# A change to a kernel

A Trainium2 kernel in Tile. Each change is traced through the code before it is run; then its result is given, and at the end why.

## The inputs

From the reference program:

~~~python
D_MODEL = 1024
BATCH = 1
SEQ = 512
DEPTH = 1
POOL_WINDOWS = (2, 4, 8, 16)
POOL_GROUPS = len(POOL_WINDOWS)
POOL_GROUP_W = 128
POOL_W = POOL_GROUPS * POOL_GROUP_W
N_HEADS = 8
HEAD_DIM = 64
N_KV_GROUPS = 2
HEADS_PER_GROUP = N_HEADS // N_KV_GROUPS
ATTN_W = N_HEADS * HEAD_DIM
KV_W = N_KV_GROUPS * HEAD_DIM
N_KV_SLOTS = 6
N_NSA_BRANCHES = 3
CMP_BLOCK = 32
CMP_STRIDE = 16
CMP_HIDDEN = 128
SEL_BLOCK = 64
N_SELECT = 16
WINDOW = 512
QUERY_CHUNK = 16
ROPE_THETA = 500000.0
ROT_DIM = HEAD_DIM // 4
N_MERGE = 2
D_FF = 2816
CONV_WIDTH = 3
IN_W = POOL_W + ATTN_W + N_KV_SLOTS * KV_W + N_HEADS * N_NSA_BRANCHES + N_MERGE * D_MODEL
RMS_EPS = 1e-6
NEG_INF = -1e30
SEL_FORCE = 1e9
kernel_name = "hybrid_pool_nsa_convffn"
_drawn_inputs = setup_inputs
def setup_inputs(seed: int = 0) -> dict:
    key = jax.random.key(seed)
    ks = jax.random.split(key, 20)
    f32 = jnp.float32
    def nrm(k, shape, s):
        return jax.random.normal(k, shape, f32) * s
    x = jax.random.normal(ks[0], (BATCH, SEQ, D_MODEL), f32)
    offsets = jax.random.randint(ks[1], (BATCH, 1), 0, 4096, dtype=jnp.int32)
    positions = (jnp.arange(SEQ, dtype=jnp.int32)[None, :] + offsets).astype(jnp.int32)
    return {
        "x": x,
        "positions": positions,
        "mix_norm_g": 1.0 + nrm(ks[2], (DEPTH, D_MODEL), 0.05),
        "w_in": nrm(ks[3], (DEPTH, D_MODEL, IN_W), D_MODEL ** -0.5),
        "q_norm_g": 1.0 + nrm(ks[4], (DEPTH, HEAD_DIM), 0.05),
        "k_norm_g": 1.0 + nrm(ks[5], (DEPTH, 3, HEAD_DIM), 0.05),
        "cmp_pe": nrm(ks[6], (DEPTH, 2, CMP_BLOCK, HEAD_DIM), 0.1),
        "cmp_w1": nrm(ks[7], (DEPTH, 2, CMP_BLOCK, HEAD_DIM, CMP_HIDDEN), (CMP_BLOCK * HEAD_DIM) ** -0.5),
        "cmp_w2": nrm(ks[8], (DEPTH, 2, CMP_HIDDEN, HEAD_DIM), CMP_HIDDEN ** -0.5),
        "pool_w": nrm(ks[9], (DEPTH, POOL_GROUPS, POOL_GROUP_W, POOL_GROUP_W), POOL_GROUP_W ** -0.5),
        "pool_scale": 1.0 + nrm(ks[10], (DEPTH, POOL_W), 0.1),
        "w_pool_out": nrm(ks[11], (DEPTH, POOL_W, D_MODEL), POOL_W ** -0.5),
        "w_nsa_out": nrm(ks[12], (DEPTH, ATTN_W, D_MODEL), ATTN_W ** -0.5),
        "w_out": nrm(ks[13], (DEPTH, D_MODEL, D_MODEL), D_MODEL ** -0.5),
        "ffn_norm_g": 1.0 + nrm(ks[14], (DEPTH, D_MODEL), 0.05),
        "w_up": nrm(ks[15], (DEPTH, D_MODEL, 2 * D_FF), D_MODEL ** -0.5),
        "conv_w": nrm(ks[16], (DEPTH, CONV_WIDTH, D_FF), CONV_WIDTH ** -0.5),
        "conv_b": nrm(ks[17], (DEPTH, D_FF), 0.01),
        "w_down": nrm(ks[18], (DEPTH, D_FF, D_MODEL), D_FF ** -0.5),
    }
def setup_inputs(seed=0):
    import zlib
    import numpy as np
    out = dict(_drawn_inputs(seed))
    spreads = {}
    factors = {'q_norm_g': 8.0, 'k_norm_g': 8.0, 'cmp_pe': 4.043, 'conv_b': 8.0}
    for name, (base, spread) in spreads.items():
        noise = np.random.default_rng([zlib.crc32(name.encode()), seed]).standard_normal(out[name].shape)
        drawn = base * np.exp(spread * noise) if base else spread * noise
        out[name] = jnp.asarray(drawn.astype(out[name].dtype))
    for name, factor in factors.items():
        out[name] = (out[name] * factor).astype(out[name].dtype)
    return out
~~~

## The kernel

This version passes the check below. Parts that the changes do not touch are left out, as marked.

~~~python
import math
from contextlib import ExitStack, contextmanager
import concourse.bass as bass
import concourse.tile as tile
from concourse import mybir
from concourse._compat import with_exitstack
F32 = mybir.dt.float32
F32R = mybir.dt.float32r
I32 = mybir.dt.int32
AF = mybir.ActivationFunctionType
ALU = mybir.AluOpType
AX = mybir.AxisListType.X
P = 128
T = 512
NT = 4
D = 1024
KD = 8
H = 8
DH = 64
NB = 31
FF = 2816
KF = 22
EPS = 1e-6
BIG = 1e30
INV = [1.0, 0.1939227432012558, 0.03760603070259094, 0.007292664609849453,
       0.0014142135623842478, 0.00027424818836152554, 5.3182957344688475e-05,
       1.0313385246263351e-05]
MAGIC = 12582912.0
# ... lines 29 to 31 left out
PAR = {}
# ... lines 33 to 37 left out
NPAR = _o
CST = {}
# ... lines 40 to 43 left out
NCST = CST["mask"][0]
PAGES = 56
RINGS = {"wraw": 3, "whi": 3, "wlo": 3}
PLAIN = 3
DIRECT = (0, 1, 3)
GROUPS = (0, 3, 7, 11, 14)
AT = (3, 8, 12, 16)
FILL = {f: (0, 0, 0, 0) for f in range(22)}
FILL.update({f: (0, 1, 0, 0) for f in range(3, 22)})
FILL[3] = (0, 4, 0, 0)
FILL.update({f: (0, 1, 1, 0) for f in range(8, 17)})
FILL.update({20: (0, 0, 0, 0), 21: (0, 0, 0, 0)})
TRIES = 12
RESERVE = 3
BASE = 5.0
LEAD = 0.1
SWITCH = 0.02
RATE = 331000.0
LANDS = (1.0, 1.0, 1.5, 1.5, 2.0, 2.0)
EXTRA = 0.7
TRIALS = ((0.6, RATE, 0.0), (1.0, RATE, 1.5), (1.6, RATE, 0.5), (1.0, 0.9 * RATE, 1.0))
AHEAD = 2
def _span(x):
    ap = [list(v) for v in x.ap]
    row = ap[0][0] or 1
    p0, f0 = divmod(x.offset, row) if ap[0][1] > 1 else (0, x.offset)
    lo = hi = f0
    for st, n in ap[1:]:
        if st < 0:
            lo += st * (n - 1)
        else:
            hi += st * (n - 1)
    return p0, p0 + ap[0][1], lo, hi + 1
def _cols(x):
    n = 1
    for _, c in list(x.ap)[1:]:
        n *= c
    return n
class Op:
    __slots__ = ("i", "eng", "calls", "cost", "tail", "land", "deps", "succ", "allocs", "tiles", "stream", "left",
                 "ready", "start", "fin", "due", "hand", "port")
    def __init__(self, i, eng, stream):
        self.i, self.eng, self.stream = i, eng, stream
        self.calls, self.cost, self.tail, self.land = [], 0.0, 0.0, 0
        self.deps, self.succ, self.allocs, self.tiles = set(), [], [], set()
        self.due, self.port = 0.0, False
class Engine:
    def __init__(self, plan, name):
        self.plan, self.name = plan, name
    def __getattr__(self, method):
        def call(*a, **kw):
            self.plan.note(self.name, method, a, kw)
        return call
class Plan:
    OUT = ("out", "accum_out", "ap")
    FIFO = ("wraw", "whi", "wlo")
    def __init__(self, nc, found):
        self.found, self.made, self.slot = found, [], {}
        self.real = {"PE": nc.tensor, "ACT": nc.scalar, "DVE": nc.vector, "POOL": nc.gpsimd, "SP": nc.sync}
        self.engines = [Engine(self, n) for n in ("PE", "ACT", "DVE", "POOL", "SP")]
        self.ops, self.tag, self.writes, self.reads, self.users = [], {}, {}, {}, {}
        self.caps, self.rank, self.count, self.psum, self.early = {}, {}, {}, set(), {}
        self.fine = set()
        self.stream, self.open, self.after = "m", None, []
        self.span, self.lead, self.base = [0, 0], LEAD, BASE
    def tile(self, pool, shape, dt, name, tag, bufs, psum=False):
        if self.found:
            if tag not in self.caps:
                for i in range(bufs):
                    pool.tile(self.found[2][tag, i], dt, name=tag, tag="%s.%d" % (tag, i), bufs=1)
            at = self.found[1][len(self.made)]
            t = pool.tile(list(shape), dt, name=name, tag="%s.%d" % (tag, at), bufs=1)
        else:
            t = pool.tile(list(shape), dt, name=name, tag=tag, bufs=bufs)
        n = t.tensor.name
        self.made.append((n, list(shape)))
        self.tag[n] = tag
        self.caps[tag] = bufs
        self.users[n] = []
        self.rank[n] = self.count.get(tag, 0)
        self.count[tag] = self.rank[n] + 1
        if psum:
            self.psum.add(n)
        return t
    @contextmanager
    def on(self, stream):
        old, self.stream = self.stream, stream
        yield
        self.stream = old
    @contextmanager
    def unit(self):
        self.open = "new"
        yield
        self.open = None
    @contextmanager
    def behind(self, *ops):
        old, self.after = self.after, list(ops)
        yield
        self.after = old
    def last(self):
        return self.ops[-1]
    def note(self, eng, method, a, kw):
        if self.open is None or self.open == "new":
            op = Op(len(self.ops), eng, self.stream)
            op.deps.update(o.i for o in self.after)
            self.ops.append(op)
            if self.open == "new":
                self.open = op
            if method == "transpose":
                op.cost += SWITCH
        else:
            op = self.open
            assert op.eng == eng
        outs = [a[0]] if a else []
        outs += [v for k, v in kw.items() if k in self.OUT and v is not None]
        ins = [v for v in a[1:] if hasattr(v, "tensor")]
        ins += [v for k, v in kw.items() if k not in self.OUT and hasattr(v, "tensor")]
        op.calls.append((method, a, kw))
        cost, tail, land = self.price(eng, method, outs, ins, a, kw)
        op.cost += cost
        op.port |= eng == "POOL" and method[:6] == "tensor" or eng == "DVE" and not any(
            x.tensor.name in self.psum for x in ins)
        op.tail = tail
        op.land = max(op.land, land)
        if kw.get("accum_op") is not None:
            ins.append(outs[0])
        for x, w in [(x, False) for x in ins] + [(x, True) for x in outs]:
            n = x.tensor.name
            if n not in self.tag:
                continue
            r = (0, 999, 0, 1 << 30) if n in self.psum and n not in self.fine else _span(x)
            past = list(self.writes.get(n, ()))
            if w:
                past += self.reads.get(n, ())
            for o, q in past:
                if o is not op and r[0] < q[1] and q[0] < r[1] and r[2] < q[3] and q[2] < r[3]:
                    op.deps.add(o.i)
            (self.writes if w else self.reads).setdefault(n, []).append((op, r))
            if not self.users[n]:
                op.allocs.append(n)
            if op not in self.users[n][-1:]:
                self.users[n].append(op)
    def price(self, eng, method, outs, ins, a, kw):
        n = max(_cols(x) for x in outs + ins)
        if method == "dma_start":
            x = outs[0]
            size = x.ap[0][1] * _cols(x) * 4 if hasattr(x, "ap") else 0
            return (0.87 if eng == "POOL" else 0.45), 0.0, size * (1.75 if kw.get("accum_op") is not None else 1.0)
        if eng == "PE":
            n = _cols(a[2])
            c = max(n / 2250.0 + (0.005 if n < 300 else 0.0), 0.109)
            return c * (2 if method == "matmul" and a[1].dtype == F32 else 1), 0.17, 0
        if eng == "ACT":
            c = 0.19 + n * 0.000835
            if any(_cols(x) == 1 for x in ins):
                c += 0.09
            if kw.get("accum_out") is not None:
                c += 0.19
            if a[2] in (AF.Sin,):
                c += 1.28
            return c, 0.0, 0
        if eng == "DVE":
            wide = [x for x in ins if _cols(x) > 1]
            if method == "tensor_tensor_reduce":
                return 0.24 + n * 0.00105, 0.0, 0
            if len(wide) > 1 or method == "tensor_reduce" or any(x.tensor.name in self.psum for x in wide):
                return 0.15 + n * (0.00105 if method != "scalar_tensor_tensor" else 0.00114), 0.0, 0
            return 0.2 + n * 0.00054, 0.0, 0
        if method == "memset":
            return 0.1 + n * 0.0008, 0.0, 0
        return 0.12 + n * 0.0023, 0.0, 0
    def run(self, key, reserve, land, rate=RATE, extra=EXTRA, fixed=None):
        ops = self.ops
        ahead = 0 if fixed else AHEAD
        engs = ("PE", "ACT", "DVE", "POOL", "SP")
        free = {t: [(0.0, "", i) for i in range(c)] for t, c in self.caps.items()}
        slot = self.slot if fixed else {}
        nxt = {t: 0 for t in self.FIFO}
        left = {n: len(u) for n, u in self.users.items()}
        clock = dict.fromkeys(engs, 0.0)
        port, now, line = [0.0, ""], [0.0], [0]
        queue = {e: [] for e in engs}
        count = dict.fromkeys(engs, 0)
        pool = {e: [] for e in engs}
        heads = {}
        for o in ops:
            o.left, o.ready, o.start, o.hand = len(o.deps), 0.0, None, []
            if o.eng == "PE":
                heads.setdefault(o.stream, []).append(o)
            elif not o.left:
                pool[o.eng].append(o)
        at = dict.fromkeys(heads, 0)
        done = {"m": 0.0, "f": 0.0}
        total = {s: sum(o.cost for o in l if s == "f" or self.span[0] <= o.i <= self.span[1]) for s, l in heads.items()}
        order = []
        def finish(o):
            for n in o.tiles:
                left[n] -= 1
                if not left[n]:
                    free[self.tag[n]].append((max(u.fin for u in self.users[n]) + 0.06, n, slot[n][1]))
            for s in o.succ:
                s.left -= 1
                s.ready = max(s.ready, o.start + o.cost if s.eng == o.eng and not o.land else o.fin + 0.06)
                if not s.left and s.eng != "PE":
                    pool[s.eng].append(s)
        def settle(limit):
            while True:
                act = [l for l in queue.values() if l and l[0][0] <= now[0]]
                t = min((l[0][0] for l in queue.values() if l and l[0][0] > now[0]), default=1e18)
                head = None
                if act:
                    l = min(act, key=lambda l: l[0][1])
                    if now[0] + l[0][1] * len(act) <= t:
                        t, head = now[0] + l[0][1] * len(act), l
                if t > limit:
                    return False
                for l in act:
                    l[0][1] -= (t - now[0]) / len(act)
                now[0] = t
                if head:
                    o = head.pop(0)[2]
                    o.fin = t + land + (extra if o.eng == "POOL" else 0.0)
                    finish(o)
                    return True
        def when(o):
            t, seen = o.ready, {}
            for n in o.allocs:
                g = self.tag[n]
                seen[g] = k = seen.get(g, 0) + 1
                f = free[g]
                if fixed:
                    past = [x[0] for x in f if x[1:] == slot[n]]
                    if not past:
                        return None
                    t = max(t, past[0])
                    continue
                if g in nxt and self.rank[n] != nxt[g] or n in self.early and self.early[n] != line[0]:
                    return None
                if len(f) < k + (0 if g != "pg" else ahead if n in self.early else reserve if o.stream == "f" else 0):
                    return None
                t = max(t, min(f)[0] if k == 1 else sorted(f)[k - 1][0])
            return max(t, clock[o.eng], port[0] if o.port and o.eng != port[1] else 0.0)
        def pick(e):
            if fixed:
                o = fixed[e][count[e]] if count[e] < len(fixed[e]) else None
                w = None if o is None or o.left else when(o)
                return None if w is None else (w, o)
            if e == "PE":
                best = None
                for s, l in heads.items():
                    if at[s] < len(l) and not l[at[s]].left:
                        w = when(l[at[s]])
                        if w is not None:
                            first = (done["m"] <= min(done["f"] + self.lead, 0.999)) == (s == "m")
                            w2 = max(w - 0.1, clock[e]) if first else w + 1e-6
                            if best is None or w2 < best[0]:
                                best = (w2, w, l[at[s]])
                return best and (best[1], best[2])
            c = [(when(o), o) for o in pool[e]]
            c = [x for x in c if x[0] is not None]
            if not c:
                return None
            m = min(x[0] for x in c)
            return min(((key[o.i], w, o.i, o) for w, o in c if w <= m + 0.12))[1::2]
        dirty = dict.fromkeys(engs, True)
        while len(order) < len(ops):
            best = None
            for e in engs:
                p = pick(e)
                if p and (best is None or p[0] < best[0]):
                    best = p
            if settle(best[0] if best else 1e17):
                continue
            if best is None:
                raise RuntimeError("no order found: %d of %d" % (len(order), len(ops)))
            w, o = best
            o.start = w
            clock[o.eng] = w + o.cost
            if o.port:
                port[:] = [w + o.cost, o.eng]
            o.fin = w + o.cost + o.tail
            if o.land:
                queue[o.eng].append([w + o.cost + 0.7, o.land / rate, o])
            count[o.eng] += 1
            if o.eng == "PE":
                at[o.stream] += 1
                if o.stream == "f" or self.span[0] <= o.i <= self.span[1]:
                    done[o.stream] += o.cost / total[o.stream]
            else:
                pool[o.eng].remove(o)
            for n in o.allocs:
                g = self.tag[n]
                f = free[g]
                past = [x for x in f if x[1:] == slot[n]][0] if fixed else min(f)
                slot[n] = past[1:]
                f.remove(past)
                for u in self.users.get(past[1], ()):
                    u.hand.append(o)
                if g in nxt:
                    nxt[g] += 1
                if n in self.early:
                    line[0] += 1
            order.append(o)
            if not o.land:
                finish(o)
        settle(1e17)
        while settle(1e17):
            pass
        self.slot = slot
        return order, max(clock.values())
    def dues(self, order):
        lost, end, due = 0.0, 0.0, {}
        for o in order:
            if o.eng == "PE":
                lost += max(0.0, o.start - end)
                end = o.start + o.cost
                due[o.i] = o.start - lost + self.base
        for o in reversed(order):
            d = due.get(o.i, 1e9)
            for s in o.succ + o.hand:
                d = min(d, s.due - 0.06 - (o.fin - o.start))
            o.due = d
    def search(self, tries, reserve):
        for n, u in self.users.items():
            for o in u:
                o.tiles.add(n)
        for o in self.ops:
            for d in o.deps:
                self.ops[d].succ.append(o)
        key = [float(o.i) for o in self.ops]
        best = None
        for i in range(tries):
            order, _ = self.run(key, reserve, LANDS[i % len(LANDS)])
            self.dues(order)
            key = [o.due for o in self.ops]
            fixed = {e: [o for o in order if o.eng == e] for e in ("PE", "ACT", "DVE", "POOL", "SP")}
            spans = sum(self.run(key, 0, *trial, fixed)[1] for trial in TRIALS)
            if best is None or spans < best[0]:
                best = (spans, [o.i for o in order], self.slot)
        size, at = {}, {n: x[1] for n, x in best[2].items()}
        for n, shape in self.made:
            home = self.tag[n], at.get(n, 0)
            if math.prod(shape) > math.prod(size.get(home, [0])):
                size[home] = shape
        for g, c in self.caps.items():
            for i in range(c):
                size.setdefault((g, i), size[g, 0])
        return best[1], [at.get(n, 0) for n, _ in self.made], size
    def emit(self):
        for i in self.found[0]:
            o = self.ops[i]
            for method, a, kw in o.calls:
                getattr(self.real[o.eng], method)(*a, **kw)
@with_exitstack
def hybrid_layer(ctx: ExitStack, tc: tile.TileContext, found, first, xT, pos, par, cst, poolw, w1, wa, wb, wf,
# ... lines 399 to 401 left out
    PE, ACT, DVE, POOL, SP = pl.engines
    sb = ctx.enter_context(tc.tile_pool(name="sb", bufs=1))
    ps = ctx.enter_context(tc.tile_pool(name="ps", bufs=1, space=bass.MemoryType.PSUM, reuse_waits="tile"))
    dr = ctx.enter_context(tc.tile_pool(name="dr", bufs=1, space=bass.MemoryType.DRAM))
    ctx.enter_context(tc.manual_schedule())
    def f32(ap):
        return ap.bitcast(F32)
    def page(name, shape=(P, T), dt=F32):
        return pl.tile(sb, shape, dt, name, "pg", PAGES)
    def soon(name, dt=F32):
        t = page(name, dt=dt)
        pl.early[t.tensor.name] = len(pl.early)
        return t
    def keep(name, shape, dt=F32, bufs=1):
        return pl.tile(sb, shape, dt, name, "t_" + name, bufs)
    def bank(tag, shape=(P, T)):
        return pl.tile(ps, shape, F32, tag, tag, {"mm": 2, "tr": 3, "av": 1, "sc": 1}[tag], psum=True)
    def split(dst_hi, dst_lo, src, scale=None):
        if scale is None:
            ACT.activation(dst_hi, src, AF.Copy)
            DVE.tensor_sub(dst_lo, src, f32(dst_hi))
        else:
            ACT.activation(dst_hi, src, AF.Copy, scale=scale)
            DVE.scalar_tensor_tensor(dst_lo, src, scale, f32(dst_hi), op0=ALU.mult, op1=ALU.subtract)
    def split_by_dma(hi, lo, x):
        ACT.activation(lo, x, AF.Copy, scale=-1.0)
        POOL.dma_start(lo, x, accum_op=ALU.add)
        ACT.activation(hi, x, AF.Copy)
    def ring(name, dt=F32):
        return pl.tile(sb, (P, 1024), dt, name, name, RINGS[name])
# ... lines 432 to 445 left out
    def flat(ap):
        return ap.rearrange("p k n -> p (k n)")
    def mm3(pt, wh, wl, xh, xl, k0, k1, koff=0, nk=None, first=0):
        nk = k1 if nk is None else nk
        for k in range(k0, k1):
            c = slice((k - koff) * P, (k - koff + 1) * P)
            with pl.unit():
                PE.matmul(pt, wh[:, c], xh[k], start=(k == first), stop=False)
                PE.matmul(pt, wh[:, c], xl[k], start=False, stop=False)
                PE.matmul(pt, wl[:, c], xh[k], start=False, stop=(k == nk - 1))
    def rsqrt(dst, v, tmp):
        y, a = dst, tmp
        DVE.tensor_copy(a, v.bitcast(I32))
        DVE.tensor_scalar(y.bitcast(I32), a, -0.5, 1597463007.0, op0=ALU.mult, op1=ALU.add)
        for _ in range(3):
            DVE.scalar_tensor_tensor(a, y, -0.5, y, op0=ALU.mult, op1=ALU.mult)
            DVE.tensor_mul(a, a, v)
            DVE.scalar_tensor_tensor(y, a, 1.5, y, op0=ALU.add, op1=ALU.mult)
# ... lines 464 to 469 left out
    def C(n):
        return cs[:, CST[n][0]:CST[n][1]]
    def R(n):
        return pr[:, PAR[n][0]:PAR[n][1]]
# ... lines 474 to 481 left out
    x0 = pl.tile(sb, (P, 8 + T), F32, "x0", "ptc", 1)
    mixg = x0[:, 0:8]
    POOL.memset(ones, 1.0)
    HALF = T // 2
# ... lines 486 to 496 left out
    def load_x(k):
        xr[k] = page("xr") if k else x0[:, 8:]
        if k:
            SP.dma_start(xr[k], xT[k])
    def round_a(k):
        wh, wl = wak[k]
        for a, b, s, e in ((xh, wh, k == 0, False), (xl, wh, False, False), (xh, wl, False, k == KD - 1)):
            for t in range(NT):
                st = a[k][:, t * P:(t + 1) * P]
                with pl.unit():
                    PE.matmul(psq[t], st, b[:, 0:512], start=s, stop=e)
                    PE.matmul(pskt[:, t // 2, t % 2], st, b[:, 512:768], start=s and t % 2 == 0, stop=e,
                              skip_group_check=True)
    def square_x(k):
        if k == 0:
            ACT.activation(acc, xr[k], AF.Square)
        else:
            sq = page("sq")
            ACT.activation(sq, xr[k], AF.Square)
            DVE.tensor_add(acc, acc, sq)
    rb = keep("rb", (P, T))
    def norm_rstd(acc_tile, dst, tag):
        pt = bank(tag)
        with pl.unit():
            for t in range(NT):
                PE.matmul(pt[:, t:t + 1], acc_tile[:, t * P:(t + 1) * P], ones[:, 0:1], start=True, stop=True)
        v = page("nrv", (P, 2, NT))
        DVE.tensor_scalar(v[:, 0], pt[:, 0:NT], 1.0 / D, EPS, op0=ALU.mult, op1=ALU.add)
        rsqrt(dst, v[:, 0], v[:, 1])
    def bcast_rstd(col, dst, tag):
        dg = page("diag", (P, NT, P))
        for t in range(NT):
            DVE.tensor_scalar_mul(dg[:, t], ident, col[:, t:t + 1])
        pt = bank(tag)
        with pl.unit():
            for t in range(NT):
                PE.matmul(pt[:, t * P:(t + 1) * P], ones, dg[:, t], start=True, stop=True)
        ACT.activation(dst, pt, AF.Copy)
    small = page("small", (P, 6, 48))
    load_x(0)
    for k in range(KD):
# ... lines 538 to 543 left out
        else:
            raw, wak[0] = ring("wraw"), (ring("whi", F32R), ring("wlo", F32R))
            for c in (slice(0, 512), slice(512, 768)):
                SP.dma_start(raw[:, c], wa[0][:, c])
                DVE.tensor_copy(wak[0][0][:, c], raw[:, c])
            cast = pl.last()
            for c in (slice(0, HALF), slice(HALF, T)):
                ACT.activation(xh[0][:, c], xr[0][:, c], AF.Copy, scale=mixg[:, 0:1])
# ... lines 552 to 569 left out
    A, KQ, KH, KL = (ang[:, i] for i in range(4))
# ... lines 571 to 609 left out
    for c, (k0, k1) in enumerate(((0, 3), (3, 6), (6, 8))):
        raw = ring("wraw")
        SP.dma_start(raw[:, :(k1 - k0) * 280], flat(wb[:, k0:k1]))
        for j in range(k1 - k0):
            home = ("pp", 10) if len(bw) < 5 else ("pt", 6)
            hi, lo = (pl.tile(sb, (P, 280), F32R, n, home[0], home[1]) for n in ("bh", "bl"))
# ... lines 616 to 640 left out
    def rope_on(x, tmp, idx, n):
        np_ = x.shape[0]
        ct = rope[:np_, 0, idx].rearrange("p a b -> p (a b)")
        for o, i in ((0, 1), (1, 0)):
            DVE.tensor_mul(tmp[:, :, o * 8:(o + 1) * 8], x[:, :, i * 8:(i + 1) * 8],
                           rope[:np_, 1, idx, o][:, None, :].to_broadcast([np_, n, 8]))
        DVE.tensor_mul(x[:, :, 0:16], x[:, :, 0:16], ct[:, None, :].to_broadcast([np_, n, 16]))
        DVE.tensor_add(x[:, :, 0:16], x[:, :, 0:16], tmp)
    def rope_qk(t):
        x, y = qp[t], kp[t]
        DVE.tensor_mul(x[:, :, 0:16], x[:, :, 0:16], gq[:, None, :].to_broadcast([P, 8, 16]))
        y4 = y.rearrange("p (b g) d -> p b g d", b=2)
        DVE.tensor_mul(y4, y4, gkv[:, 1:3][:, :, None, :].to_broadcast([P, 2, 2, DH]))
        tmp = page("rt", (P, 12, 16))
        rope_on(x, tmp[:, 0:8], t, 8)
        rope_on(y, tmp[:, 8:12], t, 4)
# ... lines 657 to 662 left out
    QT, KT = {}, {}
    def halves_of(dst, c, src):
        o = 64 - c
        ACT.activation(dst[c:c + 64], src, AF.Copy)
        DVE.tensor_sub(dst[o:o + 64], src, f32(dst[c:c + 64]))
# ... lines 668 to 695 left out
    def feature(i, hi, lo):
        wh, wl = weights(flat(wf[i]), 1024)
        pt = bank("mm")
        mm3(pt, wh, wl, hi, lo, 0, KD)
        return pt
    KC = {}
    gpy, thn = [None] * 8, [None] * 8
    tdr = [pl.tile(dr, (P, T), F32, "tdr", "tdr", 8) for _ in range(8)]
    gdr = [pl.tile(dr, (P, T), F32, "gdr", "gdr", 8) for _ in range(8)]
# ... lines 705 to 707 left out
    with pl.on("f"):
        for i in range(2):
# ... lines 710 to 715 left out
            for a in range(2):
# ... lines 717 to 719 left out
                KC[i, a] = pl.tile(sb, (P, 8, 2, 64), F32R, "kcs", ("ptc", "t_cst")[a], 1)
# ... lines 721 to 738 left out
        def gate(lst, f, base):
            pt = feature(base + f, xh, xl)
            lst[f] = page("th")
            DVE.tensor_mul(lst[f], pt, rb)
            ACT.activation(lst[f], lst[f], AF.Tanh, scale=0.5)
            if lst is thn:
                SP.dma_start(tdr[f], thn[f])
        def mix(gi):
            hi, lo = pooled[gi]
            pt = bank("mm")
            with pl.unit():
                PE.matmul(pt, pwh[:, gi], hi, start=True, stop=False)
                PE.matmul(pt, pwh[:, gi], lo, start=False, stop=False)
                PE.matmul(pt, pwl[:, gi], hi, start=False, stop=True)
            yh_, yl_ = page("yph", dt=F32R), page("ypl", dt=F32R)
            split(yh_, yl_, pt, pscale[:, gi:gi + 1])
            yph.append(yh_)
            ypl.append(yl_)
        def pool_out(c):
            wh, wl = weights(wpo[c].rearrange("p a k n -> p (a k n)"), 1024)
            for f in (2 * c, 2 * c + 1):
                o = (f % 2) * 512
                pt = bank("mm")
                mm3(pt, wh[:, o:o + 512], wl[:, o:o + 512], yph, ypl, 0, 4)
                DVE.scalar_tensor_tensor(gpy[f], gpy[f], 1.0, pt, op0=ALU.add, op1=ALU.mult)
                SP.dma_start(gdr[f], gpy[f])
# ... lines 765 to 799 left out
    for i in range(2):
        w1s = []
        for j in range(4):
            w1t = pl.tile(sb, (P, T), F32, "w1", "pp", 10)
# ... lines 804 to 830 left out
    def compress_out(i):
        pk = bank("tr")
        PE.matmul(pk[0:64, 0:64], chid[i].rearrange("p g n -> p (g n)"), w2[:, i], start=True, stop=True)
        return pk
    pk = compress_out(0)
# ... lines 836 to 844 left out
    rope_on(x, keep("kct", (64, 1, 24))[:, :, :16], 4, 1)
    ks = keep("kcsp", (64, 2, 2, DH), F32R)
    kx = x.to_broadcast([64, 2, DH])
    split(ks[:, 0], ks[:, 1], kx)
    pk = compress_out(1)
    vst = keep("vst", (P, 2, 2, P), F32R)
# ... lines 851 to 861 left out
    def compress_kt():
        pt = bank("tr")
        with pl.unit():
            for s in range(2):
                PE.transpose(pt[:, s * 64:(s + 1) * 64], f32(ks[:, s].rearrange("p a d -> p (a d)")),
                             ident[0:64, 0:64])
        ACT.activation(kcm_.rearrange("p g s n -> p s g n"), pt[:, 0:128].rearrange("p (s g n) -> p s g n", s=2, g=2), AF.Copy)
    cps, cst_ = {}, {}
    PTc = {g: pl.tile(sb, (P, 2, T), F32R, "ptc", "ptc", 1) for g in range(2)}
    def cmp_scores(g, r):
# ... lines 872 to 875 left out
        with pl.unit():
            for t in range(NT):
                for k in range(2):
                    PE.matmul(pt[:, t, k].rearrange("p s n -> p (s n)"), QT[r, t][:, 2 * g + k],
                              kcm_[:, g].rearrange("p s n -> p (s n)"), start=(t == 0 and k == 0),
                              stop=(t == NT - 1 and k == 1), skip_group_check=True)
        er = e[:, 8 * r:8 * r + 8].rearrange("p (t k) n -> p t k n", k=2)
        DVE.tensor_add(er, pt[:, :, :, 0], C("cmask").rearrange("p (t n) -> p t n", t=NT)[:, :, None]
# ... lines 884 to 898 left out
    def cmp_transpose(g):
        pts = [bank("tr", (P, NT, P)) for _ in range(2)]
        st = cst_[g].rearrange("p (r t k) a n -> p r t (k a n)", r=2, t=NT)
        with pl.unit():
            for r in range(2):
                for i in range(NT):
                    PE.transpose(pts[r][:, i], f32(st[:, r, i]), ident)
        for r in range(2):
            ACT.activation(PTc[g][:, r], pts[r].rearrange("p a b -> p (a b)"), AF.Copy)
# ... lines 908 to 910 left out
    def scores(h, i):
# ... lines 912 to 921 left out
        if n > 2:
            pp = [pl.tile(sb, (P, T), F32, "pp", "pp", 10)[:, :n * P].rearrange("p (j k) -> p j k", k=P) for _ in range(2)]
        else:
            x = pl.tile(sb, (P, T), F32, "pp", "pp", 10).rearrange("p (b j k) -> p b j k", b=2, k=P)
            pp = [x[:, b, :n] for b in range(2)]
        for b in range(2):
            DVE.tensor_tensor_reduce(out=pp[b], in0=pt[:, 0:n, b], in1=mask[:, NT - n:NT], scale=1.0,
                                     scalar=3.0e38, op0=ALU.add, op1=ALU.min, accum_out=sm[:, 0, b:b + 1])
        for b in range(2):
            ACT.activation(pp[b], pp[b], AF.Exp, bias=sm[:, 0, b:b + 1], scale=-1.0,
                           accum_out=sm[:, 1, b:b + 1])
        DVE.reciprocal(sm[:, 2], sm[:, 1])
        for b in range(2):
# ... lines 935 to 937 left out
    BLOCKS = (((0, 0), (0, 1), (0, 2), (0, 3)), ((1, 1), (1, 2), (1, 3)),
              (None, (3, 3), (2, 2), (2, 3)))
    PZ = [[page("pz", dt=F32R) for _ in range(2)] for _ in range(2)]
# ... lines 941 to 944 left out
    def transposes(h, *parts):
# ... lines 946 to 952 left out
        for (b, r), pt in zip(parts, pts):
            hi, lo = PZ[b] if r == 2 else (pl.tile(sb, (P, T), F32R, "pt", "pt", 6) for _ in range(2))
# ... lines 955 to 958 left out
    def av(h, b):
# ... lines 960 to 965 left out
        if b == 1:
            PE.matmul(o, vst[:, g, h // 2 % 2], PTc[g][:, h % 2], start=False, stop=False)
            parts = parts[::-1]
        for r, s, j, t0 in parts:
            n = 512 - t0
            v = vv[j][:, 2 * b + g]
            def low():
                PE.matmul(o[:, t0:], v.rearrange("p a d -> p (a d)"), lo[r][:, s:s + n], start=False, stop=False)
            if b == 1:
                low()
            PE.matmul(o[:, t0:], v.rearrange("p a d -> p (a d)"), hi[r][:, s:s + n],
                      start=(b == 0 and j == 0), stop=(b == 1 and j == 0))
            if b == 0:
                low()
    def av_out(h):
        o = po[h]
        c = h % 2
        tmp = keep("ot", (64, T))
        if c == 0:
            Oraw[h // 2] = keep("oraw", (P, T))
        x = Oraw[h // 2]
        ACT.activation(tmp[0:64], o[64:128], AF.Copy)
        DVE.tensor_add(x[c * 64:(c + 1) * 64], o[0:64], tmp[0:64])
        if c == 1:
            split(Oh[h // 2], Ol[h // 2], x)
# ... lines 991 to 999 left out
    extra[4, 0] = lambda: cmp_transpose(1)
    extra.update({(1, 2 + 4 * r): (lambda r=r: cmp_scores(1, r)) for r in range(2)})
    extra[2, 4] = lambda: cmp_softmax(1)
    for h in range(H):
        def nxt(i):
            if h + 1 < H:
                scores(h + 1, i)
        steps = (lambda: nxt(3), lambda: transposes(h, (0, 0), (0, 1), (0, 2)), lambda: nxt(2), lambda: None,
                 lambda: nxt(1), lambda: transposes(h, (1, 0), (1, 1), (1, 2)),
                 lambda: av(h, 0), lambda: nxt(0), lambda: av(h, 1), lambda: av_out(h))
        for si, step in enumerate(steps):
            step()
            if (h, si) in extra:
                extra[h, si]()
    tail = pl.last()
    pl.span[1] = tail.i
    turn = [0]
    def any_bank():
        turn[0] += 1
        return bank(("mm", "tr", "tr", "mm", "tr", "av")[turn[0] % 6])
    H2 = T // 2
    LO, HI = slice(0, H2), slice(H2, T)
    def sums_of(b1, b2):
        ta, tb = page("ta"), page("tb")
        DVE.tensor_sub(ta[:, :H2], b1[:, :H2], b1[:, H2:])
        DVE.scalar_tensor_tensor(ta[:, H2:], ta[:, :H2], -1.0, b2[:, H2:], op0=ALU.mult, op1=ALU.subtract)
        DVE.tensor_sub(tb[:, :H2], b2[:, H2:], b1[:, H2:])
        DVE.scalar_tensor_tensor(tb[:, H2:], ta[:, H2:], -1.0, b2[:, :H2], op0=ALU.mult, op1=ALU.subtract)
        return ta, tb
    def back(x):
        n = x.ap[1][1]
        return bass.AP(tensor=x.tensor, offset=x.offset + n - 1, ap=[list(x.ap[0]), [-1, n]])
    def product(bank_, a, b, k0, nk=4):
        ah, al = a
        bh, bl = b
        for k in range(nk):
            c = slice(k * P, (k + 1) * P)
            with pl.unit():
                for j, (w, x) in enumerate(((ah, bh), (ah, bl), (al, bh))):
                    PE.matmul(back(bank_[:, :H2]), w[:, c], back(x(k)), start=k0 and k == 0 and j == 0,
                              stop=k == nk - 1 and j == 2, skip_group_check=True)
    def raws(w, row, first, second, when):
        r1, r2 = soon("r1")[:, :w], soon("r2")[:, :w]
        with pl.behind(*when):
            SP.dma_start(r1, first)
            SP.dma_start(r2, second)
        return w, row, r1, r2
    def raws_of(i):
        if i < KF:
            return raws(512, flat(wup[i, 0]), flat(wup[i, 1, :, 0:4]), flat(wup[i, 1, :, 4:8]), begun[-1:])
        i -= KF
        if i < 4:
            return raws(512, flat(wdz[2 * i]), flat(wdz[2 * i + 1, :, 0:4]), flat(wdz[2 * i + 1, :, 4:8]), begun[-1:])
    ahead = []
    def seven(i, pre=False):
        if not ahead:
            ahead.append(raws_of(i))
        w, row, r1, r2 = ahead.pop()
        if pre:
            rl, rh = soon("ra"), soon("rb")
# ... lines 1060 to 1067 left out
        def pair():
            return soon("sh", F32R)[:, :w], soon("sl", F32R)[:, :w]
        def summed(x):
            lo, hi = soon("sl", F32R)[:, :w], soon("sh", F32R)[:, :w]
            split_by_dma(hi, lo, x)
            return hi, lo
# ... lines 1074 to 1080 left out
            a11, a12 = (tuple(q[:, i * w:(i + 1) * w] for q in a1) for i in range(2))
        s3 = soon("s3")[:, :w]
        DVE.tensor_add(s3, rl, r1)
        h5 = summed(r2)
        DVE.tensor_add(r1, r1, r2)
        h3 = summed(s3)
        DVE.tensor_add(rl, rl, r1)
        h1 = summed(r1)
        h2 = pair()
        split(*h2, rl)
        DVE.tensor_add(rh, rh, rl)
        h4 = summed(rh)
        return [a11, a12, h1, h2, h3, h4, h5]
    def seven_into(o0, o1, w, mv, nk, done, last):
        a11, a12, h1, h2, h3, h4, h5 = w
        bx, by = any_bank(), any_bank()
        def add(o, half, b, c):
            (DVE.tensor_add if c > 0 else DVE.tensor_sub)(o[:, half], o[:, half], b[:, :H2])
        product(bx, a11, mv(0, 0), True, nk)
        ACT.activation(by[:, :H2], bx[:, :H2], AF.Copy)
        if last:
            last()
        def rest():
            bq = any_bank()
            product(bq, h1, mv(2, 0), True, nk)
            add(o1, HI, bq, -1)
            product(by, h2, mv(2, 1), False, nk)
            add(o0, HI, by, 1)
            product(bx, a12, mv(1, 0), False, nk)
            add(o0, LO, bx, 1)
            done(0, LO)
            product(by, h3, mv(3, 0), False, nk)
            add(o1, HI, by, -1)
            done(1, HI)
            product(bq, h4, mv(1, 1), False, nk)
            add(o0, HI, bq, 1)
            done(0, HI)
            def end():
                product(by, h5, mv(3, 1), False, nk)
                add(o1, LO, by, -1)
                done(1, LO)
            return end
        return rest()
    mh, ml, nots = [None] * KD, [None] * KD, []
    for c in (0, 2, 1, 3):
        wh, wl = weights(wno[c].rearrange("p a k n -> p (a k n)"), 1024, "v")
        for f in (2 * c, 2 * c + 1):
            o = (f % 2) * 512
            pt = any_bank()
            mm3(pt, wh[:, o:o + 512], wl[:, o:o + 512], Oh, Ol, 0, 4)
            nots.append(pl.last())
            m = page("tn")
            with pl.behind(tail):
# ... lines 1134 to 1146 left out
    def take(f):
        gh[f], gl[f] = page("gh", dt=F32R), page("gl", dt=F32R)
        split(gh[f], gl[f], x2[f], ffng[:, f:f + 1])
        if f:
            sq = page("sq")
            ACT.activation(sq, x2[f], AF.Square)
            DVE.tensor_add(acc, acc, sq)
        else:
            ACT.activation(acc, x2[f], AF.Square)
    begun, pre = [], {}
    for p in range(4):
        if p == 2:
            begun.append(tail)
            pre[PLAIN] = seven(PLAIN, True)
        for f in (p, p + 4):
            x2[f] = pl.tile(sb, (P, T), F32, "x2", "pp", 10)
# ... lines 1163 to 1166 left out
            mm3(pt, wh, wl, mh, ml, 0, KD)
            tail = pl.last()
            DVE.scalar_tensor_tensor(x2[f], pt, 0.5, x2[f], op0=ALU.mult, op1=ALU.add)
            take(f)
# ... lines 1171 to 1175 left out
    tt, t2 = ([x[:, 0], x[:, 1], y] for x, y in
              ((pl.tile(sb, (P, 2, T), F32R, "th", n, 1), pl.tile(sb, (P, T), F32R, "th", "t_" + m, 1))
               for n, m in (("ptc", "vst"), ("t_cst", "mask"))))
    tt.append(page("th", dt=F32R))
    t3 = [pl.tile(sb, (P, T), F32R, n, "t_" + n, 1) for n in ("oraw", "ot")]
    b11 = [[pl.tile(sb, (P, T), F32R, "nh", "pt", 6) for _ in range(2)] for _ in range(2)]
    def halves(k):
# ... lines 1183 to 1188 left out
        nh[k + 4] = pl.tile(sb, (P, T), F32R, "nh", "pt", 6) if k < 2 else page("nh", dt=F32R)
        nl[k + 4] = pl.tile(sb, (P, T), F32R, "nl", "pp", 10) if k < 2 else page("nl", dt=F32R)
        split_by_dma(nh[k + 4], nl[k + 4], u[1])
        for i, x in enumerate(sums_of(*u)):
            th[k, i] = tt[k] if i == 0 else t2[k] if k < 3 else t3[0]
            tl[k, i] = page("tl", dt=F32R) if k or i else t3[1]
            (split_by_dma if i else split)(th[k, i], tl[k, i], x)
    def conv(f, g, pg):
        t = page("ft")
        ACT.activation(t, pg, AF.Identity, scale=convw[:, f, 2:3], bias=convb[:, f:f + 1])
        DVE.scalar_tensor_tensor(t[:, 1:], g[:, :T - 1], convw[:, f, 1:2], t[:, 1:], op0=ALU.mult, op1=ALU.add)
        DVE.scalar_tensor_tensor(t[:, 2:], g[:, :T - 2], convw[:, f, 0:1], t[:, 2:], op0=ALU.mult, op1=ALU.add)
        ACT.activation(t, t, AF.Silu)
        return t
    zh, zl, ylast = {}, {}, {}
    LAST = GROUPS[-1]
    def split_y(f, y):
        ylast[f] = y
        if f >= LAST and f % 2 == 0:
            q = page("yq", dt=F32R)
            yh[f], yl[f] = q[:, LO], q[:, HI]
            split(yh[f], yl[f], y[:, LO])
            return
# ... lines 1212 to 1218 left out
    def movy(i, half):
        c = slice(half * H2, (half + 1) * H2)
        if i < 2:
            return tuple((lambda k, q=q: q[LAST + 2 * k + i][:, c]) for q in (yh, yl))
        return tuple((lambda k, q=q: q[k, i - 2][:, c]) for q in (zh, zl))
    def up_plain(f):
        pts = []
        for s in range(2):
            wh, wl = weights(flat(wup[f, s]), 1024, "v" if f in DIRECT else "d")
            pt = any_bank()
            if f == 0 and s == 1:
                mm3(pt, wh, wl, gh, gl, 0, 5, nk=KD)
                bcast_rstd(rstd2, rb, "tr")
            mm3(pt, wh, wl, gh, gl, 5 if f == 0 and s == 1 else 0, KD)
            pts.append(pt)
            if s == 0:
                begun.append(pl.last())
            if f == 0 and s == 0:
                norm_rstd(acc, rstd2, "tr")
        pg, pv = pts
# ... lines 1239 to 1244 left out
    def mov(i, half):
        if i == 0:
            return (lambda k: nh[k]), (lambda k: nl[k])
        if i == 1:
            return tuple((lambda k, q=q: q[k + 4][:, half * H2:(half + 1) * H2]) for q in (nh, nl))
        return tuple((lambda k, q=q: q[k, i - 2][:, half * H2:(half + 1) * H2]) for q in (th, tl))
    held, fills = [], []
    def finish():
        while held:
            held.pop(0)()
    def fill(n, free=False):
        for _ in range(n):
            if fills:
                fills.pop(0)(free)
    def dn_group(g):
# ... lines 1260 to 1262 left out
        def load(c):
            box[c] = weights(wdn[c, :, 2 * P * a0:2 * P * a1], 2 * n * P, "v")
        def part(pt, c, a, k0, k1):
            wh, wl = box[c]
            s = slice(a * n * P, (a + 1) * n * P)
            mm3(pt, wh[:, s], wl[:, s], yh, yl, a0 + k0, a0 + k1, koff=a0, nk=a1, first=a0)
        def one(c, a, free):
            if a == 0:
                load(c)
            pt = any_bank() if free else bank("sc", (P, 2, T))[:, 0]
            part(pt, c, a, 0, n)
            DVE.tensor_add(x2[2 * c + a], pt, x2[2 * c + a])
        def both(free):
            load(0)
            pts = any_bank(), any_bank()
            for k0, k1 in ((0, n - 1), (n - 1, n)):
                for a in range(2):
                    part(pts[a], 0, a, k0, k1)
            for a in range(2):
                DVE.tensor_add(x2[a], pts[a], x2[a])
# ... lines 1283 to 1287 left out
    def up_fast(f, n1, n2, n3):
        a11, a12, h1, h2, h3, h4, h5 = pre.get(f) or seven(f)
        bx, by, bq = any_bank(), any_bank(), any_bank()
        half = [page("u1")]
        u2, u3 = half[0][:, :H2], half[0][:, H2:]
        g, y = page("fg"), page("y")
        product(bx, a11, mov(0, 0), True)
        begun.append(pl.last())
        ACT.activation(by[:, :H2], bx[:, :H2], AF.Copy)
        more = list(held)
        del held[:]
        if more:
            more[0]()
        fill(n1, f == PLAIN)
        product(by, h2, mov(2, 1), False)
        ACT.activation(u2, by[:, :H2], AF.Copy)
        if more:
            more[1]()
        fill(n3)
        product(bq, h1, mov(2, 0), True)
        product(bx, a12, mov(1, 0), False)
        ACT.activation(g[:, :H2], bx[:, :H2], AF.Copy)
        fill(n2)
        product(by, h3, mov(3, 0), False)
        ACT.activation(u3, by[:, :H2], AF.Copy)
        DVE.tensor_add(y[:, H2:], bq[:, :H2], u3)
        def end1():
            product(by, h5, mov(3, 1), False)
            DVE.tensor_copy(y[:, :H2], by[:, :H2])
        def end2():
            product(bq, h4, mov(1, 1), False)
            DVE.tensor_add(g[:, H2:], bq[:, :H2], u2)
            t = conv(f, g, g)
            DVE.scalar_tensor_tensor(y, y, -1.0, t, op0=ALU.mult, op1=ALU.mult)
            split_y(f, y)
        held.extend((end1, end2))
    for f in range(KF):
        if f in AT:
            dn_group(AT.index(f))
        fill(FILL[f][0], True)
        if f < PLAIN:
            up_plain(f)
        else:
            up_fast(f, *FILL[f][1:])
        if f == 0:
            for k in range(4):
                halves(k)
    fill(1, True)
    finish()
    fill(9, True)
    def put(f, c):
        if f > 5:
            SP.dma_start(out[f, :, c], x2[f][:, c])
        elif c == (LO if f % 2 else HI):
            SP.dma_start(out[f], x2[f])
    last = None
    for p in range(4):
        w7 = seven(KF + p)
        last = seven_into(x2[2 * p], x2[2 * p + 1], w7, movy, 4, lambda i, c, p=p: put(2 * p + i, c), last)
    last()
    if found is None:
        return pl.search(TRIES, RESERVE)
    pl.emit()
_INS = ["first", "xT", "pos", "par", "cst", "poolw", "w1", "wa", "wb", "wf", "wpo", "wno", "wout", "wup", "wdn", "wdz"]
def _layout(x, positions, mix_norm_g, w_in, q_norm_g, k_norm_g, cmp_pe, cmp_w1, cmp_w2, pool_w,
# ... lines 1353 to 1356 left out
    A = {}
# ... lines 1358 to 1365 left out
    def cols(a, n):
        return f(a)[0].reshape(n, P).T
    def stack2(a):
        return a.reshape(16, 2, DH, -1).transpose(1, 2, 0, 3).reshape(P, 16, -1)
# ... lines 1370 to 1402 left out
    def tiles(w):
        k, m = w.shape
        return w.reshape(k // P, P, m // P, P).transpose(2, 1, 0, 3)
# ... lines 1406 to 1416 left out
def kernel(**inputs):
# ... lines 1418 to 1424 left out
    for _ in range(2):
        nc = _bacc.Bacc("TRN2", target_bir_lowering=False, num_devices=1)
        args = [nc.dram_tensor(n, a.shape, _mybir.dt.from_np(a.dtype), kind="ExternalInput").ap()
                for n, a in arrays.items()]
        args.append(nc.dram_tensor("out", (KD, P, T), F32, kind="ExternalOutput").ap())
# ... lines 1430 to 1432 left out
    got = r.results[0]["out"].reshape(D, T).T
    return _np.ascontiguousarray(got)[None]
~~~

## The check

Each version is built for the chip and then run in the instruction-level simulator with its race detector on. The run must end, and the outputs must be finite and agree with the reference within bounds. A version can fail by a data race, a semaphore race, a deadlock, NaN or inf, wrong values, a read of memory that it has not written, or a refusal by the build. The simulator fills memory that was never written with NaN and refuses most reads of bytes that still belong to an earlier tile. Tile gives a tile its slot at its first write; tiles of one tag take their slots in the order in which the code first writes them, while other ready work may be reordered; a deadlock over slots is found when the kernel is built.

## Change 1, to the kernel above

~~~diff
--- before.py
+++ after.py
@@ -193,22 +193,23 @@
             n = _cols(a[2])
             c = max(n / 2250.0 + (0.005 if n < 300 else 0.0), 0.109)
             return c * (2 if method == "matmul" and a[1].dtype == F32 else 1), 0.17, 0
+        few = sum(_cols(x) == 1 for x in ins)
         if eng == "ACT":
-            c = 0.19 + n * 0.000835
-            if any(_cols(x) == 1 for x in ins):
-                c += 0.09
-            if kw.get("accum_out") is not None:
-                c += 0.19
+            c = 0.19 + n * 0.00085 + 0.095 * few
             if a[2] in (AF.Sin,):
                 c += 1.28
-            return c, 0.0, 0
+            if kw.get("accum_out") is not None:
+                return 0.30 + n * 0.0008, 0.2, 0
+            over = 0.115 if any(x.tensor.name in self.psum for x in ins) else 0.1
+            return c - over, over, 0
         if eng == "DVE":
             wide = [x for x in ins if _cols(x) > 1]
-            if method == "tensor_tensor_reduce":
-                return 0.24 + n * 0.00105, 0.0, 0
+            c = 0.155 + 0.06 * few
             if len(wide) > 1 or method == "tensor_reduce" or any(x.tensor.name in self.psum for x in wide):
-                return 0.15 + n * (0.00105 if method != "scalar_tensor_tensor" else 0.00114), 0.0, 0
-            return 0.2 + n * 0.00054, 0.0, 0
+                c += n * 0.00105
+            else:
+                c += n * 0.00054
+            return c - 0.085, 0.085, 0
         if method == "memset":
             return 0.1 + n * 0.0008, 0.0, 0
         return 0.12 + n * 0.0023, 0.0, 0
@@ -243,7 +244,7 @@
                     free[self.tag[n]].append((max(u.fin for u in self.users[n]) + 0.06, n, slot[n][1]))
             for s in o.succ:
                 s.left -= 1
-                s.ready = max(s.ready, o.start + o.cost if s.eng == o.eng and not o.land else o.fin + 0.06)
+                s.ready = max(s.ready, o.fin + 0.06 if s.eng != o.eng or o.land else o.start + o.cost if o.eng == "PE" else o.fin + 0.035)
                 if not s.left and s.eng != "PE":
                     pool[s.eng].append(s)
         def settle(limit):
@@ -1029,10 +1030,10 @@
     def back(x):
         n = x.ap[1][1]
         return bass.AP(tensor=x.tensor, offset=x.offset + n - 1, ap=[list(x.ap[0]), [-1, n]])
-    def product(bank_, a, b, k0, nk=4):
+    def product(bank_, a, b, k0, nk=4, ks=None):
         ah, al = a
         bh, bl = b
-        for k in range(nk):
+        for k in ks or range(nk):
             c = slice(k * P, (k + 1) * P)
             with pl.unit():
                 for j, (w, x) in enumerate(((ah, bh), (ah, bl), (al, bh))):
@@ -1102,9 +1103,15 @@
             last()
         def rest():
             bq = any_bank()
-            product(bq, h1, mv(2, 0), True, nk)
-            add(o1, HI, bq, -1)
-            product(by, h2, mv(2, 1), False, nk)
+            if last:
+                product(bq, h1, mv(2, 0), True, nk)
+                add(o1, HI, bq, -1)
+                product(by, h2, mv(2, 1), False, nk)
+            else:
+                for ks in (range(nk - 1), (nk - 1,)):
+                    product(bq, h1, mv(2, 0), True, nk, ks)
+                    product(by, h2, mv(2, 1), False, nk, ks)
+                add(o1, HI, bq, -1)
             add(o0, HI, by, 1)
             product(bx, a12, mv(1, 0), False, nk)
             add(o0, LO, bx, 1)
~~~

### Trace

1. The hunks in order.
 - Hunk 1, `price`: adds `few`. ACT and DVE calls now return a smaller `cost` plus a nonzero `tail`, and the separate `tensor_tensor_reduce` price goes. It touches no buffer directly, but the prices feed `run`, so they touch issue order and the slot indices of tags with several slots.
 - Hunk 2, `finish`: a same-engine successor that is not on PE becomes ready at `o.fin + 0.035` instead of at `o.start + o.cost`.
 - Hunk 3, `product`: a new argument `ks`, and the loop `for k in ks or range(nk)`.
 - Hunk 4, `seven_into.rest`: when `last` is None, the `bq`/`h1` and `by`/`h2` products are interleaved as k = 0..2 and then k = 3. The subtract from `bq` comes after both. It touches the PSUM tiles `bq` and `by`, the page tiles h1 and h2, and o1's HI half.

2. Can `few` fail on some operand? `few = sum(_cols(x) == 1 for x in ins)` sits after the `dma_start` and PE returns. It therefore sees ACT, DVE and POOL calls only, and `n = max(_cols(x) for x in outs + ins)` has already called `_cols` on the same objects. A memset has empty `ins`, so few = 0. This closes.

3. Can a cost become zero or negative and break the simulated clock? For ACT with n = 1 and one PSUM input: 0.19 + 0.00085 + 0.095 − 0.115 = 0.171. With n = 512 and no scalars: 0.19 + 0.435 − 0.1 = 0.525. For DVE with n = 1, the least is 0.155 + 0.00054 + 0.06 − 0.085, about 0.13. For ACT with `accum_out`: 0.30 or more. All are positive. `op.tail = tail` is read in `o.fin = w + o.cost + o.tail`, a field that existed already. The Sin surcharge is skipped only where `accum_out` is given, and that changes an estimate and nothing else.

4. Is a wrong estimate able to make a wrong program? `note` builds `op.deps` from spans, not from times. `run` appends an op only when `left` is 0; a DMA is finished in `settle`, after its landing, and other ops in `finish(o)` after `order.append(o)`. A successor thus always comes later in `order` than its producers. A slot returns to `free` only when `left[n]` reaches 0, so the next owner's first op also comes after every earlier user. `emit` issues in that order. The printed code contains no explicit semaphore calls, so Tile derives the waits from the emitted accesses, and a cycle would need an op emitted before something it waits for. The printed loops exclude that for any positive prices.

5. Hunk 2: is `o.fin` set when `finish` reads it? For non-DMA ops, `o.fin = w + o.cost + o.tail` precedes `finish(o)`. For DMA ops, `o.fin = t + land + ...` stands directly before `finish(o)`. The conditional parses as: cross-engine or landing → fin + 0.06; else PE → start + cost; else fin + 0.035. It sets a simulated time only and removes no real wait.

6. Can the fixed replay find no op? It needs `x[1:] == slot[n]`, where `slot[n]` holds the previous owner and the index. The previous owner's users all precede in the recorded order, and each engine list keeps that order. The earliest unfinished op of the recorded order is always startable, so the replay ends.

7. Hunk 3: is `ks or range(nk)` right? `range(3)` has length 3 and is truthy; `(3,)` is truthy; None gives range(4). With nk = 4 the flags for bq are: k = 0, j = 0 gives start True; k = 1 and k = 2 start False; k = 3, j = 2 gives stop True. There is exactly one start, since `k == 0` does not recur in the second part. With k0 False, `by` never starts, in either order.

8. Hunk 4: which calls take the new branch? `last` is a parameter of `seven_into` and is not rebound there. For p = 0 it is None, so the else branch runs. For p = 1..3 it is the returned `end`, a function, so the old order stays. Weights: h1 and h2 are pairs of `[:, :w]` with w = 512, and column slices for k = 0..3 reach 512. Movers: `movy(2, half)` reads `zh[k, 0]` and `zl[k, 0]` for k = 0..3, the same keys as before.

9. Does interleaving disturb accumulation? `start=True` on bq clears written bits over bq's own bank. The Trainium skill, on the PSUM page, puts the zero region at the 2 KiB bank times the written quadrants. by is another live tile; `bank` gives (P, T) F32, which is 2 KiB or one whole bank. So bq's clear cannot reach by.

10. by is seeded by `ACT.activation(by[:, :H2], bx[:, :H2], AF.Copy)` and then accumulated without start. Per the skill, ACT writes leave the bits alone, so columns 0..255 need bits set by an earlier user of that bank. This is where new slot choices could matter: `norm_rstd` and `bcast_rstd` in "tr" use several starts in one bank, leaving only the last columns set, as do the multi-transpose tiles. Which by could inherit such a bank?

11. Counting `any_bank`: 8 calls in the `wno` loop. The bank line of the x2 loop is left out; with one call per f it makes 16. Then `turn[0] = 17` is set, and up_plain 0 to 2 take turns 18 to 23: indices 0, 1, 2, 3, 4, 5, i.e. mm, tr, tr, mm, tr, av. up_fast(3) has bx = turn 24 (mm), by = turn 25 (tr), bq = turn 26 (tr). The printed "mm" users such as `mm3` and `mix` write all 512 columns. After `bcast_rstd`, "tr" is taken at turns 20 and 22 by full writes and at turns 25 and 26 for 256-column products that set columns 0..255. `past = min(f)` chooses the slot freed earliest, so three slots rotate. A later by in "tr" meets a refreshed bank unless the rotation skips one slot for several turns. The new prices make that no likelier. For `seven_into`, many more turns have passed.

12. DVE order on o1 and o0: the subtract from bq to o1 HI still precedes `add(o0, HI, by, 1)` and all later adds. bq's next writer is `product(bq, h4, ..., False)`, which `note` makes depend on the bq read. by's next writer, h3, depends on the by read. Each element receives the same terms in the same order, so the values do not move.

13. Page pressure: h1 now lives until h2 exists. Could `run` raise "no order found"? The pages of `soon` go in line order, r1, r2, then h5, h3, h1, h2, h4. At p = 0 the pages of the `nh`/`th` operands are released after the last up_fast products, out of 56. Needing h2 before h1's release costs at most two more pages. Lines of `seven` are left out, so no exact total; the wait is on pages that earlier ops free.

14. Weighing: the prices alter only order and slots under exact dependencies, and the interleave preserves flags, banks and sums. The riskiest new access is the accumulation into by in a possibly different physical bank; `past = min(f)`, with full-column users in between, closes it as likely, not as certain. The forecast is a pass.

Verdict before the run: it passes the check (chance of passing: 90 in 100).

### Result

The version deadlocked.

~~~text
DeadlockException: Deadlock detected!
Tile tb_1596 (needed by I-7432, InstTensorScalarPtr from kernel.py::397) is waiting for a slot of tag 'pg.43' of pool 'sb' (bufs=1); all of that tag's slots are held by ta_1595.
Tile r1_1660 (needed by I-7573, InstDMACopy from kernel.py::397) is waiting for a slot of tag 'pg.25' of pool 'sb' (bufs=1); all of that tag's slots are held by sh_1608.
If the tiles on a line above must be live at the same time, raise bufs= for their tag or give some of them another tag.
  line 1437, in kernel: with _tile.TileContext(nc) as tc:
~~~

## Trying a fix

The message says that `tb_1596` needs `pg.43` at a TensorScalarPtr, I-7432, while its sibling `ta_1595` holds it. In `sums_of`, `tb` is named first by a `tensor_sub` into `tb[:, :H2]`; the `scalar_tensor_tensor` into `tb[:, H2:]` reads `ta`. `note` puts `allocs` on the first and finds no overlap between the two spans, so no dependency. `when` checks only `allocs`: the second can issue first, `ta` drops to zero users, and the first then takes `ta`'s page. The emitted second write needs `pg.43` while it reads its holder. The new prices and `o.fin + 0.035` likely exposed this order; step 4 assumed it impossible. `r1_1660`, waiting on `pg.25` of `sh_1608`, is likely downstream. A repair must let no user precede the allocator. In `run` this covers every such tile; a dependency in `note` would also wait for DMA landings.

~~~diff
--- before.py
+++ after.py
@@ -237,5 +237,5 @@
         done = {"m": 0.0, "f": 0.0}
         total = {s: sum(o.cost for o in l if s == "f" or self.span[0] <= o.i <= self.span[1]) for s, l in heads.items()}
-        order = []
+        order, live = [], set()
         def finish(o):
             for n in o.tiles:
@@ -268,4 +268,6 @@
                     return True
         def when(o):
+            if any(n not in live and n not in o.allocs for n in o.tiles):
+                return None
             t, seen = o.ready, {}
             for n in o.allocs:
@@ -338,4 +340,5 @@
                 past = [x for x in f if x[1:] == slot[n]][0] if fixed else min(f)
                 slot[n] = past[1:]
+                live.add(n)
                 f.remove(past)
                 for u in self.users.get(past[1], ()):
~~~

Every operation now waits until its tiles have slots in the simulated order, so `ta` stays live until the second write of `tb`, and the two receive different pages. The allocator always has a lower index, and the replay respects the recorded order. The added risk is page pressure: an operation that formerly overtook its allocator now holds its inputs longer, and `run` could raise "no order found". New slots could also expose a PSUM seed fault. Both seem less likely than a pass. Chance of passing: 82 in 100.

The patched version passed the check.

The run confirms that keeping every user behind the operation that takes its tile's slot clears both lines of the message, though it was not run on a chip. The patch cures the fault for the check and keeps all of change 1. It gives up one freedom: an independent second writer may no longer be issued before the op that `note` charged with the slot. `dues` does not weigh this wait. The guard in `when` covers every tile, so no other place needs mending.

## Why change 1 failed

The deciding rule is that a tile gets its slot at its first write as emitted, not at the one that the planner noted first; it comes from the check's statement, and the message confirms it. The lines of `note` and `run` that charge and free slots stood in the passing kernel too. Only the order that the planner found without change 1 protected them. Which hunk moved that order is not shown, since hunk 4 changes the planned ops as well.

On a chip. The build stops while the instructions are being ordered, so no program exists and nothing reaches a chip.

The trace in hindsight. Step 4 went wrong: "the next owner's first op also comes after every earlier user." It assumed that the op in `op.allocs` is the first to run. `note` picks it by program order, while deps come only from overlap and from `behind`, and `run` reorders by price. Testing the claim on a tile written in two halves would have shown the gap, and `sums_of` prints one. The step's close, that the printed loops exclude a cycle for any positive prices, is false for the same reason, and step 14 ("exact dependencies") leaned on it. That this particular order would be chosen needed the search itself.

A lesser slip: step 13's page order leaves out `s3`, which comes before h5. Step 11 closed bank inheritance only as likely; the patched version keeps every line of change 1, so its run bears the step out for the order found there.

To carry over. When a change re-prices a planner that reorders ops and assigns slots, check that the op charged with taking each slot must run first, or that the slot is charged to whichever op does, above all for tiles whose parts are written by independent ops.
